# A change to a kernel

A Trainium2 kernel in Tile. Each change is traced through the code before it is run; then its result is given, and at the end why.

## The inputs

From the reference program:

~~~python
D_MODEL = 1024
BATCH = 1
SEQ = 512
DEPTH = 2
GRID_W = 64
CTX_LEN = 256
CONV_W = 1024
CONV_K = 3
N_HEADS = 8
N_KV_HEADS = 2
HEAD_DIM = 128
GROUP = N_HEADS // N_KV_HEADS
Q_BLOCK = 128
ROPE_THETA = 10000.0
ROPE_AXIS_DIM = HEAD_DIM // 2
ROPE_PAIRS = ROPE_AXIS_DIM // 2
ATTN_SCALE = HEAD_DIM ** -0.5
GLA_HEADS = 4
GLA_DK = D_MODEL // 2
GLA_DV = D_MODEL
GLA_DKH = GLA_DK // GLA_HEADS
GLA_DVH = GLA_DV // GLA_HEADS
GLA_RANK = 16
GLA_TAU = 16.0
GLA_CHUNK = 64
N_BRANCH = 3
EPS = 1e-6
IN_SPLITS = (CONV_W, CONV_W, CONV_W, CONV_W,
             N_HEADS * HEAD_DIM, N_KV_HEADS * HEAD_DIM, N_KV_HEADS * HEAD_DIM,
             N_HEADS * HEAD_DIM,
             GLA_DK, GLA_DK, GLA_DV, GLA_RANK, GLA_RANK, GLA_DV,
             N_BRANCH * D_MODEL)
IN_WIDTH = sum(IN_SPLITS)
kernel_name = "hybrid_conv_gqa_gla_prefix_dit"
_drawn_inputs = setup_inputs
def setup_inputs(seed: int = 0) -> dict:
    key = jax.random.key(seed)
    ks = jax.random.split(key, 24)
    n = jax.random.normal
    f32 = jnp.float32
    return {
        "x": n(ks[0], (BATCH, SEQ, D_MODEL), f32),
        "c": n(ks[1], (BATCH, D_MODEL), f32),
        "ctx": n(ks[2], (BATCH, CTX_LEN, D_MODEL), f32),
        "c_ctx": n(ks[3], (D_MODEL,), f32),
        "w_ada": n(ks[4], (DEPTH, D_MODEL, 3 * D_MODEL), f32) * D_MODEL ** -0.5,
        "b_ada": 0.02 * n(ks[5], (DEPTH, 3 * D_MODEL), f32),
        "g_pre": 1.0 + 0.02 * n(ks[6], (DEPTH, D_MODEL), f32),
        "g_post": 1.0 + 0.02 * n(ks[7], (DEPTH, D_MODEL), f32),
        "w_in": n(ks[8], (DEPTH, D_MODEL, IN_WIDTH), f32) * D_MODEL ** -0.5,
        "conv_w": n(ks[9], (DEPTH, CONV_K, CONV_W), f32) * CONV_K ** -0.5,
        "q_norm_g": 1.0 + 0.02 * n(ks[10], (DEPTH, HEAD_DIM), f32),
        "k_norm_g": 1.0 + 0.02 * n(ks[11], (DEPTH, HEAD_DIM), f32),
        "w_decay_fwd": n(ks[12], (DEPTH, GLA_RANK, GLA_DK), f32) * GLA_RANK ** -0.5,
        "b_decay_fwd": 0.01 * n(ks[13], (DEPTH, GLA_DK), f32),
        "w_decay_bwd": n(ks[14], (DEPTH, GLA_RANK, GLA_DK), f32) * GLA_RANK ** -0.5,
        "b_decay_bwd": 0.01 * n(ks[15], (DEPTH, GLA_DK), f32),
        "gla_norm_g": 1.0 + 0.02 * n(ks[16], (DEPTH, GLA_DVH), f32),
        "w_br_conv": n(ks[17], (DEPTH, CONV_W, D_MODEL), f32) * CONV_W ** -0.5,
        "w_br_attn": n(ks[18], (DEPTH, N_HEADS * HEAD_DIM, D_MODEL), f32) * (N_HEADS * HEAD_DIM) ** -0.5,
        "w_br_gla": n(ks[19], (DEPTH, GLA_DV, D_MODEL), f32) * GLA_DV ** -0.5,
        "b_gate": 0.02 * n(ks[20], (DEPTH, N_BRANCH * D_MODEL), f32),
        "w_out": n(ks[21], (DEPTH, D_MODEL, D_MODEL), f32) * D_MODEL ** -0.5,
    }
def setup_inputs(seed=0):
    import zlib
    import numpy as np
    out = dict(_drawn_inputs(seed))
    spreads = {}
    factors = {'g_post': 3.634,
     'q_norm_g': 8.0,
     'k_norm_g': 8.0,
     'b_decay_fwd': 8.0,
     'b_decay_bwd': 8.0,
     'gla_norm_g': 8.0,
     'b_gate': 8.0}
    for name, (base, spread) in spreads.items():
        noise = np.random.default_rng([zlib.crc32(name.encode()), seed]).standard_normal(out[name].shape)
        drawn = base * np.exp(spread * noise) if base else spread * noise
        out[name] = __import__('jax').numpy.asarray(drawn.astype(out[name].dtype))
    for name, factor in factors.items():
        out[name] = (out[name] * factor).astype(out[name].dtype)
    return out
~~~

## The kernel

This version passes the check below. Parts that the changes do not touch are left out, as marked.

~~~python
from contextlib import ExitStack
import numpy as np
import concourse.bass as bass
import concourse.tile as tile
from concourse import mybir
from concourse._compat import with_exitstack
F32 = mybir.dt.float32
F32R = mybir.dt.float32r
BF16 = mybir.dt.bfloat16
U8 = mybir.dt.uint8
AF = mybir.ActivationFunctionType
ALU = mybir.AluOpType
AX = mybir.AxisListType
P = 128
D = 1024
NK = D // P
NLAT, NCTX = 512, 256
NT = NLAT + NCTX
DEPTH = 2
HD = 128
# ... lines 21 to 24 left out
O_Q, O_K, O_V, O_ZA = 4096, 5120, 5376, 5632
O_GQ, O_GK, O_GV, O_RF, O_ZG, O_MG = 6656, 7168, 7680, 8704, 8736, 9760
V_PRE, V_ADA, V_GATE, V_CONV, V_DF, V_DB, V_GN, V_N = 0, 8, 24, 48, 72, 76, 80, 82
PARTS = ((0, 0), (0, 1), (1, 0))
# ... lines 29 to 35 stand in the diff
    "q_ctx": (2400, 1500), "q": (1500, 1500), "q_rope": (2500, 2500), "q_rot": (2500, 2500), "q_tr0": (5000, 5000),
    "q_tr1": (1500, 1950), "values": (1000, 1000), "weights": (1500, 1500), "scores": (2000, 2500),
    "g_r": (1920, 2400), "g_q": (1500, 1500), "g_parts": (0, 0), "g_decays": (1000, 1000), "g_k": (1500, 1500),
# ... lines 39 to 43 left out
class Unit:
    def __init__(self, load, prep=None, ring="raw", out="hl", ns=1460.0):
        self.load, self.prep, self.ring, self.out, self.ns = load, prep, ring, out, ns
# ... lines 47 to 53 stand in the diff
def weave(main, side):
    total, want = sum(s.cost for s in main), sum(s.lat for s in side)
    scale = total / max(want, 1e-9)
    out, i, done, need = [], 0, 0.0, 0.0
    for s in side:
        need += s.lat * scale
        while i < len(main) and done + 1e-6 < need:
            done += main[i].cost
            out.append(main[i])
            i += 1
        out.append(s)
    return out + main[i:]
@with_exitstack
def trunk(ctx, tc, T, out):
# ... lines 68 to 70 left out
    dram = ctx.enter_context(tc.tile_pool(name="dram", bufs=1, space=bass.MemoryType.DRAM))
    ctx.enter_context(tc.manual_schedule())
    def H(dt=F32, name="h"):
        return pool.tile([P, NT], dt, tag="H", bufs=16, name=name)
    def G(dt=F32, name="g"):
        return pool.tile([P, NT], dt, tag="G", bufs=13, name=name)
    def M(dt=F32, name="m"):
        return pool.tile([P, NT], dt, tag="M", bufs=2, name=name)
    def L(dt=F32, name="l"):
        return pool.tile([P, 512], dt, tag="L", bufs=3, name=name)
    def small(shape, name, bufs=2, dt=F32):
# ... lines 82 to 86 left out
    mm, act, dve, pl = nc.tensor.matmul, nc.scalar, nc.vector, nc.gpsimd
    load = nc.sync.dma_start
    def tt(o, a, b, op, e=dve):
        e.tensor_tensor(out=o, in0=a, in1=b, op=op)
# ... lines 91 to 96 stand in the diff
    mhalf = pool.tile([P, 1], F32, name="mhalf")
    cst = pool.tile([P, NK, 32], F32, name="cst")
    mod = pool.tile([P, 512], F32, name="mod")
    def new_raw():
        return pool.tile([P, 1024], F32, tag="raw", bufs=RAW_BUFS, name="raw")
    def tr(o, i, n=P):
        nc.tensor.transpose(o, i, ident[:n, :n])
    def rstd_of(ms, n):
        r = small([P, 12], "rstd", bufs=3)[:, :n]
        tt(r, ms, mhalf.to_broadcast([P, n]), ALU.pow, pl)
# ... lines 107 to 116 left out
    def unit(w, cols, k0, nk, split=True):
        n = nk * sum(c[1] for c in cols)
        def start(u):
            u.raw = new_raw()
            rv = u.raw[:, :n].rearrange("p (k c) -> p k c", k=nk)
            at = 0
            for c0, cw in cols:
                load(out=rv[:, :, at:at + cw], in_=w[k0 * P:(k0 + nk) * P, c0:c0 + cw].rearrange("(k p) c -> p k c", p=P))
                at += cw
# ... lines 126 to 133 stand in the diff
        return [unit(w, cols, 0, 4), unit(w, cols, 4, 4)]
    def new_h():
        return pool.tile([P, 2 * NT], F32R, tag="hT", bufs=NK, name="hT")
# ... lines 137 to 148 left out
        if kb in hTa:
# ... lines 150 to 155 left out
    def gemm_a(ps, w, src, kbs=range(NK)):
        for kb in kbs:
# ... lines 158 to 161 left out
        for kb in range(NK):
# ... lines 163 to 166 left out
    def col_steps(u, src, ntok, evac, before=None, side=False):
        st = {}
        c = (24 * (216 + (109 if ntok > NLAT else 0))) / 4
        halves = ((0, NLAT), (NLAT, NT)) if side else ((0, HN), (HN, NT))
        segs = [slice(*x) for x in halves] if ntok > NLAT else [slice(0, ntok)]
        def piece(i):
# ... lines 173 to 180 left out
            gemm_a(st["ps"], u.val, src, range(2 * i, 2 * i + 2))
# ... lines 182 to 185 left out
    def pair_units(wa, ca, wb, cb):
        raws, val = [], {}
        def start(u, w, c0):
            u.raw = new_raw()
            load(out=u.raw.rearrange("p (k c) -> p k c", k=NK), in_=w[:, c0:c0 + P].rearrange("(k p) c -> p k c", p=P))
# ... lines 191 to 202 stand in the diff
            tt(blocks(b, 0), blocks(b, 0), blocks(b, 1), ALU.add, pl)
            tt(blocks(a, 0), blocks(b, 0), blocks(a, 0), ALU.subtract, pl)
            tt(blocks(a, 1), blocks(a, 1), blocks(a, 0), ALU.subtract, pl)
# ... lines 206 to 227 stand in the diff
    def pair_steps(wa, ca, wb, cb, evac):
        up, us, ua, u1, ud, val = pair_units(wa, ca, wb, cb)
        st = {}
        qs, rest = range(NQ), range(2 * NQ, NK)
        half = lambda kb, t: [hTa[kb][:, s, t * HN:(t + 1) * HN] for s in range(2)]
        even, odd = [2 * q for q in qs], [2 * q + 1 for q in qs]
        lo, up_ = slice(0, HN), slice(HN, NT)
        def product(name, ks, xs, more=None):
            ps = psB()[:, :HN]
            todo = [(val[name](k), x) for k, x in zip(ks, xs)]
            if more is not None:
                todo += [(val[more[0]](k), half(k, more[1])) for k in rest]
# ... lines 240 to 271 left out
    def small_vectors(l, vec, start=None):
# ... lines 273 to 288 left out
            v = pool.tile([P, V_N], F32, tag="vec", bufs=2, name="vec")
# ... lines 290 to 298 left out
    def ada_unit(l, cols, kb):
        def go(u):
            raw = new_raw()
# ... lines 302 to 305 left out
    def ada_rows(l, cols, r0s):
        us = [ada_unit(l, cols, kb) for kb in range(NK)]
# ... lines 308 to 321 left out
    def to_columns(vec, k0, nk, r0s, c0, rows):
        pt = psB()
# ... lines 324 to 342 left out
        us, st = [], {}
        for k0, nk in ((0, 3), (3, 3), (6, 2)):
# ... lines 345 to 377 left out
        act.copy(out=gb[t, j], in_=pb)
# ... lines 379 to 405 left out
        act.copy(out=ht[:, 0, :], in_=hf)
# ... lines 407 to 411 left out
    def attention(l, nq, u_dram, z_d=None, z_done=()):
        w = T["w_in"][l]
        S = []
# ... lines 415 to 471 left out
        def burst_out(st, n, heads, extra=None):
            ps, tbs = st["ps"][n]
# ... lines 474 to 481 left out
        for g in range(2):
            kv, K = {}, {}
            us = units_b(w, [(O_K + g * HD, HD), (O_V + g * HD, HD)])
            def take_v(ps, tbs, K=K):
# ... lines 486 to 488 left out
                src = ps[:, :n * 256].rearrange("p (b c) -> p b c", c=256)[:, :, P:]
                hi, lo = (t[:, tbs[0] * P:(tbs[0] + n) * P].rearrange("p (b c) -> p b c", c=P) for t in K["v"])
# ... lines 491 to 502 left out
            for hp in range(2):
                h0 = g * 4 + hp * 2
# ... lines 505 to 522 left out
                def scores(n, Q=Q, K=K):
                    j, tp = n["j"], n["tp"]
                    n["pe"] = []
                    for tb in (2 * tp, 2 * tp + 1):
                        ps = psA()
                        qs = slice(tb * P, (tb + 1) * P)
                        k0 = 0 if tp < 2 else NLAT
# ... lines 530 to 532 left out
                        mx, nmx, sm, rs = (small([P, 1], s, bufs=4) for s in ("mx", "nmx", "sm", "rs"))
# ... lines 534 to 538 left out
                def weights(n, h0=h0):
                    tp = n["tp"]
                    blocks = range(6) if tp < 2 else range(4, 6)
                    k0 = blocks[0] * P
                    n["pT"] = []
                    n["U"] = L(name="uo")
                    if z_d is not None:
                        h = h0 + n["j"]
                        assert h in z_done
                        load(out=n["U"][:, 256:], in_=z_d[h * P:(h + 1) * P, tp * 256:(tp + 1) * 256])
                    for i0 in range(0, len(blocks), 3):
                        pt = psA()
                        nb = min(3, len(blocks) - i0)
                        for qi in range(2):
                            for i in range(nb):
                                kc = slice(blocks[i0 + i] * P, (blocks[i0 + i] + 1) * P)
                                tr(pt[:, i * 256 + qi * P:i * 256 + (qi + 1) * P], n["pe"][qi][0][:, kc])
                        hl = (G(F32R, name="pThi"), G(F32R, name="pTlo"))
                        sub_parts(hl[0][:, :nb * 256], hl[1][:, :nb * 256], pt[:, :nb * 256])
                        n["pT"].append(hl)
                def normal(n):
# ... lines 560 to 566 stand in the diff
                    po = psB()
                    for i, kb in enumerate(blocks):
                        for z, (a, b) in enumerate(PARTS):
                            mm(po[:, :256], lhsT=K["v"][a][:, kb * P:(kb + 1) * P],
                               rhs=n["pT"][i // 3][b][:, (i % 3) * 256:(i % 3 + 1) * 256],
                               start=(i == 0 and z == 0), stop=(i == len(blocks) - 1 and z == 2))
                    U = n["U"][:, :256]
                    if z_d is not None:
                        tt(U, po[:, :256], n["U"][:, 256:], ALU.mult)
                    else:
                        act.copy(out=U, in_=po[:, :256])
                    h = h0 + n["j"]
                    later.append(lambda: load(out=u_dram[h * P:(h + 1) * P, tp * 256:(tp + 1) * 256], in_=U))
                ns = [{"j": j, "tp": tp} for j in range(2) for tp in range(nq // 256)]
                for i in range(len(ns) + 2):
                    if i >= 2:
                        S.append(Step(lambda n=ns[i - 2], f=values: f(n), cost=2000, lat=slack("values")))
                    if 1 <= i <= len(ns):
                        S.append(Step(lambda n=ns[i - 1], f=weights: f(n), cost=1300, lat=slack("weights")))
                    if i < len(ns):
                        def sn(n=ns[i], f=scores, g_=normal):
                            f(n)
                            g_(n)
# ... lines 590 to 596 stand in the diff
        S = []
        R = {}
        def load_r(u):
            u.raw = new_raw()
            pl.memset(u.raw, 0.0)
            rv = u.raw.rearrange("p (k c) -> p k c", k=NK)
            for i in range(3):
                load(out=rv[:, :, 32 * i:32 * i + 32], in_=w[:, O_RF:O_RF + 32].rearrange("(k p) c -> p k c", p=P))
        ur = Unit(load_r, lambda u: split_unit(u, 1024, NK))
        def evac_r(ps, st):
            R["r"] = G(F32R, name="rT")
# ... lines 608 to 615 left out
        Hds = [{} for _ in range(4)]
        S.append(Step(lambda: decay_weights(0, Hds[0])))
        S += side_cols(ur, NT, evac_r, slack("g_r"))
        heads = []
        def decay_weights(h, Hd):
            raw = L(name="wdr")[:96, :256].rearrange("p (d c) -> p d c", d=2)
            pl.memset(raw, 0.0)
            for d, name in enumerate(("w_decay_fwd", "w_decay_bwd")):
                for i in range(3):
                    r0 = 32 * i + 16 * d
                    load(out=raw[r0:r0 + 16, d, :], in_=T[name][l][:, h * P:(h + 1) * P])
            Hd["wraw"] = raw
        def decay_parts(Hd):
            wd = G(F32R, name="wd")[:96, :256].rearrange("p (d c) -> p d c", d=2)
            raw = Hd["wraw"]
# ... lines 631 to 657 left out
        for h in range(4):
# ... lines 659 to 665 left out
            def v_burst(us, tbs, big, Hd=Hd):
# ... lines 667 to 671 left out
                at = 0
# ... lines 673 to 763 left out
                            dve.scalar_tensor_tensor(out=new, in0=Hd["S"][d][c], scalar=Hd["tot"][:, d, c:c + 1],
                                                     in1=ps[:, o:o + 256], op0=ALU.mult, op1=ALU.add)
                        Hd["S"][d][order[d][i + 1]] = new
            def outs(cp, Hd=Hd, v_of=v_of):
                ps = psA()
                ss = small([P, 2], "sso", bufs=3)
                for i in range(2):
                    c = 2 * cp + i
# ... lines 772 to 776 left out
                    for z, (a, b) in enumerate(terms):
                        mm(ps[:, i * 256:(i + 1) * 256], lhsT=a[:, cs], rhs=b, start=(z == 0), stop=(z == len(terms) - 1))
# ... lines 779 to 809 stand in the diff
            S += side_cols(unit_a(w, O_GK + h * HD), NT, evac_k, slack("g_k"))
            S.append(Step(lambda Hd=Hd: decays2(Hd), lat=slack("g_decays2")))
            uv = units_b(w, [(O_GV + h * DVH, DVH)])
            S.append(Step(diagonal, cost=1000, lat=slack("g_diag")))
            for lev in range(7):
                S.append(Step(lambda lev=lev, f=level: f(lev), cost=1000, lat=slack("g_lev0" if lev == 0 else "g_lev")))
# ... lines 816 to 819 left out
            if h == 3:
                S[-1].last_h = True
# ... lines 822 to 829 stand in the diff
            ncp = nqb // 2
            for i in range(ncp + 2):
                if i >= 2:
# ... lines 833 to 838 stand in the diff
            S = []
        return heads
    def conv_y(l, nq, vec, sink, kbs=range(NK)):
        w = T["w_in"][l]
        segs = [(0, NLAT)] + ([(NLAT, NT)] if nq > NLAT else [])
        S = []
        for kb in kbs:
# ... lines 846 to 848 left out
            def evac_c(ps, st, c=c):
                c["u"] = H(name="u")
# ... lines 851 to 857 left out
            def taps(i, c=c, tap=tap):
# ... lines 859 to 861 left out
                    pl.tensor_scalar(out=c["cv"][:, :nq], in0=u[:, :nq], scalar1=tap(1), scalar2=None, op0=ALU.mult)
                cv = c["cv"]
# ... lines 864 to 866 left out
            def evac_z(ps, st, c=c):
                sz = c["u"] = M(name="sz")
# ... lines 869 to 871 left out
            def evac_b(ps, st, c=c, kb=kb):
                cv = c["cv"]
                for x, p in ps:
                    tt(cv[:, x], cv[:, x], p, ALU.mult)
                y = c["u"]
                tt(y[:, :nq], cv[:, :nq], y[:, :nq], ALU.mult)
                sink(kb, y)
            for o, f in ((O_CC, evac_c), (O_CX, evac_x), (O_CZ, evac_z), (O_CB, evac_b)):
                steps = col_steps(unit_a(w, o + kb * P), src_h, nq, f, side=nq > NLAT and o in (O_CC, O_CX))
                if o == O_CZ and kb > 0:
                    for i, s_ in enumerate(steps):
                        s_.fn = (lambda g=s_.fn, i=i, t_=taps: (g(), t_(i)))
                elif o == O_CZ:
# ... lines 885 to 891 stand in the diff
        def conv_pairs(kb):
            c = {}
# ... lines 894 to 900 stand in the diff
                if i == 0:
                    c["cv"] = H(name="cv")
                    pl.tensor_scalar(out=c["cv"], in0=u, scalar1=tap(1), scalar2=None, op0=ALU.mult)
                cv = c["cv"]
                for a, b in ((0, NLAT), (NLAT, NT))[i - 2:i - 1] if i >= 2 else ():
                    for o, x, w_ in ((cv[:, a + 1:b], u[:, a:b - 1], tap(0)), (cv[:, a:b - 1], u[:, a + 1:b], tap(2))):
                        dve.scalar_tensor_tensor(out=o, in0=x, scalar=w_, in1=o, op0=ALU.mult, op1=ALU.add)
            def evac_zb(z, d):
# ... lines 909 to 916 stand in the diff
                zb[i].fn = (lambda g=zb[i].fn, i=i: (g(), taps(i)))
            return pair_steps(w, O_CC + kb * P, w, O_CX + kb * P, evac_cx) + zb
        def act_pairs(off, dst, func, bias_at=None, done=None):
            S = []
            for kb in range(0, NK, 2):
                def evac(c, d, kb=kb):
                    e = H(name="e2")
                    bias = (lambda k: {}) if bias_at is None else (
                        lambda k: {"bias": vec["v"][:, bias_at + k:bias_at + k + 1]})
                    act.activation(out=e, in_=d, func=func, **bias(kb + 1))
                    act.activation(out=c, in_=c, func=func, **bias(kb))
                    exp_table()
                    store(dst[rows(kb), :], c)
                    store(dst[rows(kb + 1), :], e)
                    if done is not None:
                        done.extend((kb, kb + 1))
                S += pair_steps(w, off + kb * P, w, off + (kb + 1) * P, evac)
# ... lines 934 to 940 stand in the diff
            load(out=u.raw, in_=src[kb * P:(kb + 1) * P, :])
        return [Unit(lambda u, kb=kb: start(u, kb), lambda u: Y.append(split_to(u.raw, NT)), out="now", ns=1100.0) for kb in range(NK)]
    def behind(before, us, products, cost):
        g = [Step(lambda: None, [u], cost) for u in us]
        p = products
        S = before[:-4] + [g[0], before[-4], g[1], before[-3], g[2], before[-2], g[3], before[-1]]
        S += [p[0], p[4], g[4], g[5], p[1], p[5], g[6], g[7], p[2], p[6], p[3], p[7]]
        return S + p[8:]
    def split_to(src, n, where=None):
        where = where or H
        hi, lo = where(F32R, name="hi"), where(F32R, name="lo")
        sub_parts(hi[:, :n], lo[:, :n], src)
        return hi, lo
    def gated_y(l, nq, off, u_dram, Y):
        S = []
        for kb in range(NK):
# ... lines 957 to 959 left out
            def evac(ps, st):
                sz = M(name="sz")
# ... lines 962 to 966 left out
    def branch(l, nq, br, wname, Y, vec, mg_dram, sg_d=None):
        def src_y(kb, c):
            return [t[:, c] for t in Y[kb]]
        S = []
        for nb in range(NK):
# ... lines 972 to 980 left out
            def before(st, c=c, rows=rows, tile_of=tile_of):
# ... lines 982 to 984 left out
                if br > 0:
                    st["m"] = tile_of(name="m")
                    load(out=st["m"][:, :nq], in_=mg_dram[br - 1][rows, :nq])
            def evac_y(ps, st, c=c, rows=rows):
                sg = c["sg"]
                for x, p in ps:
                    tt(sg[:, x], sg[:, x], p, ALU.mult)
                if br > 0:
                    tt(sg[:, :nq], sg[:, :nq], st["m"][:, :nq], ALU.add)
                later.append(lambda: load(out=mg_dram[br][rows, :nq], in_=sg[:, :nq]))
            if sg_d is None:
                S += col_steps(unit_a(T["w_in"][l], O_MG + br * D + nb * P), src_h, nq, evac_g)
            S += col_steps(unit_a(T[wname][l], nb * P), src_y, nq, evac_y, before)
# ... lines 998 to 1004 stand in the diff
                sz[kb] = H(name="sz")
                act.activation(out=sz[kb][:, :nq], in_=ps[0][1], func=AF.Silu)
            early += col_steps(unit_a(w, O_ZG + kb * P), src_h, nq, evac_z)
        for nb in range(NK):
            def evac_g(ps, st, nb=nb):
                sg[nb] = H(name="sg")
# ... lines 1011 to 1032 stand in the diff
                pl.dma_start(out=st["m"][:, :nq], in_=mg_dram[1][nb * P:(nb + 1) * P, :nq])
                if sg_d is not None:
                    sg[nb] = G(name="sg")
                    load(out=sg[nb], in_=sg_d[nb * P:(nb + 1) * P, :])
            def evac_y(ps, st, nb=nb):
                t = sg[nb]
                for x, p in ps:
                    tt(t[:, x], t[:, x], p, ALU.mult)
# ... lines 1041 to 1048 stand in the diff
        S = []
        o0, gb, fl = {}, {}, {}
        ps0 = {}
        u0 = [unit(w, [(0, 512)], 2 * i, 2) for i in range(4)]
        u1 = [unit(w, [(512, 512)], 2 * i, 2) for i in range(4)]
        def prep_wo(u):
            rv = u.raw.rearrange("p (k c) -> p k c", k=2)
            u.val = []
            for k in range(2):
                b = h_base[2 * u1.index(u) + k] = new_h()
# ... lines 1059 to 1063 left out
        def first(i):
# ... lines 1065 to 1126 left out
        at = {(3, 1): (0, 4), (4, 0): (4, 8), (4, 1): (8, 12), (5, 0): (12, 16)}
# ... lines 1128 to 1142 left out
    prog = []
# ... lines 1144 to 1153 left out
        load(out=ident, in_=T["ident"])
# ... lines 1155 to 1161 left out
        a = pool.tile([P, V_N], F32, tag="vec", bufs=2, name="avec")[:, :24]
# ... lines 1163 to 1178 left out
    def set_masks(l0, l1):
        n = (l1 - l0) * P
        raw = M(name="mraw")[:, :n]
        pl.dma_start(out=raw, in_=T["masks"][:, l0:l1, :].rearrange("p l t -> p (l t)"))
        pl.tensor_copy(out=masks[:, l0:l1, :].rearrange("p l t -> p (l t)"), in_=raw)
    def h_steps(t, kbs, vec, on_dve=False):
        tbs = (4, 5) if t else (0, 1, 2, 3)
        st, S = {"dve": 1} if on_dve else {}, []
        for kb in kbs:
            S.append(Step(lambda kb=kb: make_h(kb, [xn[tb] for tb in tbs], t, vec, st)))
            S.append(Step(lambda kb=kb: make_h_low(kb, t, st)))
        return S
    x0T = {}
# ... lines 1192 to 1198 stand in the diff
        if kb % 2:
            act.copy(out=f, in_=ps[:, :NT])
        else:
            dve.tensor_copy(out=f, in_=ps[:, :NT])
    def first_h(q, vec):
        f, T_ = x0T, {}
        def scaled():
            for kb in (2 * q, 2 * q + 1):
                for t, c in ((0, slice(0, NLAT)), (1, slice(NLAT, NT))):
                    sc, sh = vec["sc"][:, t, kb:kb + 1], vec["sh"][:, t, kb:kb + 1]
                    dve.tensor_scalar(out=f[kb][:, c], in0=f[kb][:, c], scalar1=sc, scalar2=sh, op0=ALU.mult, op1=ALU.add)
                act.copy(out=hTa[kb][:, 0, :], in_=f[kb])
        def sums():
# ... lines 1212 to 1218 left out
            lo, up = slice(0, HN), slice(HN, NT)
# ... lines 1220 to 1223 left out
        def low():
            for kb in (2 * q, 2 * q + 1):
                tt(hTa[kb][:, 1, :], f[kb], hTa[kb][:, 0, :].bitcast(F32), ALU.subtract)
        def parts():
            for i in (2, 1, 3, 4):
                if q < NQ:
                    v = H(F32R, name="tx").rearrange("p (s n) -> p s n", s=2)
                    sub_parts(v[:, 0, :], v[:, 1, :], T_[i])
                    TX[i][q] = [v[:, 0, :], v[:, 1, :]]
        return [Step(scaled), Step(sums), Step(low), Step(parts)]
    def zipped(*lists):
        return [s for group in zip(*lists) for s in group]
# ... lines 1236 to 1239 left out
    sv = small_vectors(0, v0, pl.dma_start)
    prog += [Step(setup, cost=3500.0)]
    tbs = (0, 1, 2, 3, 4, 5)
    prog += [Step(lambda tb=tb: load_x0(tb), cost=1460.0) for tb in tbs[:4]]
    quarters = [ada_quarter(q, v0) for q in range(4)]
    prog[-1].opens = list(quarters[0][0][0].units)
    def norm_steps(tbs):
        S = []
        for i in range(len(tbs) + 1):
            if i < len(tbs):
                S.append(Step(lambda tb=tbs[i]: norm_x0(tb)))
            if i > 0:
                S.append(Step(lambda tb=tbs[i - 1]: scale_x0(tb)))
        return S
# ... lines 1254 to 1260 stand in the diff
        vec = vecs[l]
        u_att = dram.tile([D, NT], F32, name=f"u_att{l}")
        u_gla = dram.tile([D, NT], F32, name=f"u_gla{l}")
        mg_dram = [dram.tile([D, NT], F32, name=f"mg{l}_{b}") for b in range(2)]
        merged = []
        Ya, Yb = [], []
        keep = lambda kb, y, Ya=Ya, nq=nq: Ya.append(split_to(y[:, :nq], nq))
        y_d = [dram.tile([D, NT], F32, name=f"sp{i}") for i in range(6)] if l == 0 else None
        if l == 0:
            keep = lambda kb, y, dst=y_d[0]: later.append(lambda: load(out=dst[:P, :], in_=y))
        conv = conv_y(l, nq, vec, keep, range(1) if l == 0 else range(NK))
        z_done = []
        att = attention(l, nq, u_att, y_d[4] if l == 0 else None, z_done)
        C, X, Z = conv[:4], conv[4:8], conv[8:12]
        if l == 0:
# ... lines 1276 to 1282 stand in the diff
        else:
            hs = lagged(h_steps(0, range(NK), vec))
# ... lines 1285 to 1326 stand in the diff
            prog += w_out(l, (0, 1, 2, 3), merged, xn, [])
    units, last_use, hold = [], {}, {}
    for i, s in enumerate(prog):
        if s.opens:
            for u in s.opens:
                hold[id(u)] = i + 1
        for u in s.units:
# ... lines 1334 to 1380 stand in the diff
        for f in pending:
            f()
# ... lines 1383 to 1397 left out
        same = (i[:, None] // (2 * m)) == (i[None, :] // (2 * m))
# ... lines 1399 to 1421 left out
~~~

## The check

Each version is built for the chip and then run in the instruction-level simulator with its race detector on. The run must end, and the outputs must be finite and agree with the reference within bounds. A version can fail by a data race, a semaphore race, a deadlock, NaN or inf, wrong values, a read of memory that it has not written, or a refusal by the build. The simulator fills memory that was never written with NaN and refuses most reads of bytes that still belong to an earlier tile. Tile gives a tile its slot at its first write; tiles of one tag take their slots in the order in which the code first writes them, while other ready work may be reordered; a deadlock over slots is found when the kernel is built. The race detector takes semaphore waits and drains, with what follows from them, as order. Queue order serves between TensorE's matmuls and transposes, except in the row-tile case below; on another engine it does not order a compute instruction's write after an earlier compute instruction's read, whatever the distance. It also counts as data races, when nothing orders them, two engines on one PSUM bank and 32-partition quadrant, reads included; two matmuls from different row tiles of one tiling mode into one bank and quadrant; and two Pool instructions in which different Q7 cores both read or both write the same 16 partitions, the cores being counted from each operand's start partition. A wait on an engine's compute instruction covers its earlier compute instructions. Most reads of SBUF or PSUM bytes last written under another tensor's name are refused, padding included.

## Change 1, to the kernel above

~~~diff
--- before.py
+++ after.py
@@ -29,7 +29,8 @@
 RAW_BUFS, HL_BUFS = 4, 4
 LOAD_NS = 3500.0
 SETTLE_NS = 2500.0
-AHEAD = {"raw": RAW_BUFS, "G": 4, "hl": HL_BUFS, "wo": 4, "s1": 1, "now": 99, "none": 99}
+REST_NS = 1000.0
+AHEAD = {"raw": RAW_BUFS, "G": 5, "hl": HL_BUFS, "wo": 4, "s1": 1, "now": 99, "none": 99}
 HN, NQ = NT // 2, 3
 SLACK = {
     "kv_ctx": (2400, 1500), "kv": (1500, 1200), "k_rope": (1000, 2000), "k_rot": (2500, 2500), "k_tr": (4000, 4000),
@@ -47,7 +48,7 @@
         self.raw = self.val = None
         self.until = self
         self.follows, self.wait = None, 0.0
-        self.done = -1e9
+        self.done, self.prepped, self.split, self.rest = -1e9, False, False, None
 class Step:
     def __init__(self, fn, units=(), cost=1.0, lat=0.0, opens=()):
         self.fn, self.units, self.cost, self.lat, self.opens = fn, list(units), cost, lat, opens
@@ -91,6 +92,9 @@
     def sub_parts(hi, lo, src):
         act.copy(out=hi, in_=src)
         tt(lo, src, hi.bitcast(F32), ALU.subtract)
+    def halves(hi, lo, src):
+        act.copy(out=hi, in_=src)
+        return lambda: tt(lo, src, hi.bitcast(F32), ALU.subtract)
     ident = pool.tile([P, P], F32, name="ident")
     masks = pool.tile([P, 7, P], U8, name="masks")
     one = pool.tile([P, 1], F32, name="one")
@@ -126,8 +130,8 @@
         return Unit(start, (lambda u: split_unit(u, n, nk)) if split else None)
     def split_unit(u, n, nk):
         hl = pool.tile([P, 2, 1024], F32R, tag="hl", bufs=HL_BUFS, name="hl")
-        sub_parts(hl[:, 0, :n], hl[:, 1, :n], u.raw[:, :n])
         u.val = [hl[:, s, :n].rearrange("p (k c) -> p k c", k=nk) for s in range(2)]
+        return halves(hl[:, 0, :n], hl[:, 1, :n], u.raw[:, :n])
     def unit_a(w, c0):
         return unit(w, [(c0, P)], 0, NK)
     def units_b(w, cols):
@@ -191,12 +195,12 @@
             raws.append(u.raw)
         def blocks(raw, k):
             return raw[:, :NQ * 256].rearrange("p (q two c) -> p q two c", q=NQ, two=2)[:, :, k, :]
-        def split(n, raw):
+        def split(name, n, raw):
             hl = pool.tile([P, 2, 1024], F32R, tag="hl", bufs=HL_BUFS, name="hl")
-            sub_parts(hl[:, 0, :n], hl[:, 1, :n], raw[:, :n])
-            return lambda kb: [hl[:, s, kb * P:(kb + 1) * P] for s in range(2)]
+            val[name] = lambda kb: [hl[:, s, kb * P:(kb + 1) * P] for s in range(2)]
+            return halves(hl[:, 0, :n], hl[:, 1, :n], raw[:, :n])
         def prep_p(u):
-            val["p"] = split(1024, raws[0])
+            return split("p", 1024, raws[0])
         def prep_sums(u):
             a, b = raws
             r = slice(NQ * 256, 1024)
@@ -206,22 +210,26 @@
             if NQ < 4:
                 tt(a[:, r], a[:, r], b[:, r], ALU.subtract, pl)
         def prep_a(u):
-            val["a"] = split(1024, raws[0])
+            return split("a", 1024, raws[0])
         def prep_s1(u):
             a, b = raws
             s1 = pool.tile([P, 2, NQ * P], F32R, tag="s1", bufs=1, name="s1")
             v = lambda i: s1[:, i, :].rearrange("p (q c) -> p q c", q=NQ)
-            sub_parts(v(0), v(1), blocks(b, 0))
-            tt(blocks(b, 0), blocks(b, 1), blocks(a, 0), ALU.subtract, pl)
             val["s1"] = lambda q: [s1[:, s, q * P:(q + 1) * P] for s in range(2)]
+            low = halves(v(0), v(1), blocks(b, 0))
+            def rest():
+                low()
+                tt(blocks(b, 0), blocks(b, 1), blocks(a, 0), ALU.subtract, pl)
+            return rest
         def prep_d(u):
-            val["d"] = split(1024, raws[1])
+            return split("d", 1024, raws[1])
         up = Unit(lambda u: start(u, wa, ca), prep_p)
         us = Unit(lambda u: start(u, wb, cb), prep_sums, out="none")
         ua = Unit(lambda u: None, prep_a, ring="none", ns=0.0)
         u1 = Unit(lambda u: None, prep_s1, ring="none", out="s1", ns=0.0)
         ud = Unit(lambda u: None, prep_d, ring="none", ns=0.0)
         up.until, us.until = u1, ud
+        us.follows, u1.follows = up, ua
         ua.follows, ua.wait = us, 6000.0
         ud.follows, ud.wait = u1, 4000.0
         return up, us, ua, u1, ud, val
@@ -560,7 +568,7 @@
                     k0 = 0 if n["tp"] < 2 else NLAT
                     for pe, sm, rs in n["pe"]:
                         dve.reciprocal(out=rs, in_=sm)
-                        dve.tensor_scalar(out=pe[:, k0:], in0=pe[:, k0:], scalar1=rs, scalar2=None, op0=ALU.mult)
+                        act.activation(out=pe[:, k0:], in_=pe[:, k0:], func=AF.Copy, scale=rs)
                 def values(n, K=K, h0=h0):
                     tp = n["tp"]
                     blocks = range(6) if tp < 2 else range(4, 6)
@@ -590,7 +598,7 @@
                         S.append(Step(sn, cost=1950, lat=slack("scores")))
         return S
     later = []
-    def gla(l, nq, u_dram, vec, sz):
+    def gla(l, nq, u_dram, vec, sz, z_d=None, z_done=()):
         w = T["w_in"][l]
         slack = lambda name: SLACK[name][l]
         nqb = nq // P
@@ -779,31 +787,45 @@
                 for i in range(2):
                     square_sum(ps[:, i * 256:(i + 1) * 256], ss[:, i:i + 1])
                 Hd["o", cp] = (ps, rstd_of(mean_eps(ss, 2, DVH), 2))
-            def scaled(cp, Hd=Hd):
+            def scaled(cp, Hd=Hd, h=h):
                 ps, r = Hd["o", cp]
                 o = L(name="on")
                 for i in range(2):
                     dve.tensor_scalar(out=o[:, i * 256:(i + 1) * 256], in0=ps[:, i * 256:(i + 1) * 256],
                                       scalar1=r[:, i:i + 1], scalar2=None, op0=ALU.mult)
                 Hd["on", cp] = o
+                if z_d is not None:
+                    assert 2 * h + 1 in z_done
+                    Hd["z", cp] = L(name="zg")
+                    load(out=Hd["z", cp].rearrange("p (j t) -> p j t", j=2),
+                         in_=z_d[2 * h * P:(2 * h + 2) * P, cp * 256:(cp + 1) * 256].rearrange("(j p) t -> p j t", p=P))
             def out_tr(cp, Hd=Hd, h=h):
                 pt, o = psB(), Hd["on", cp]
                 for j in range(2):
                     for i in range(2):
                         tr(pt[:, (2 * j + i) * P:(2 * j + i + 1) * P], o[:, i * 256 + j * P:i * 256 + (j + 1) * P])
-                if h == 3:
+                if z_d is not None:
+                    if h == 3 and cp == 0:
+                        for j in range(2):
+                            sz[6 + j] = G(name="y")
+                    for j in range(2):
+                        y = sz[6 + j][:, cp * 256:(cp + 1) * 256] if h == 3 else o[:, j * 256:(j + 1) * 256]
+                        dve.scalar_tensor_tensor(out=y, in0=pt[:, j * 256:(j + 1) * 256], scalar=vec["v"][:, V_GN + j:V_GN + j + 1],
+                                                 in1=Hd["z", cp][:, j * 256:(j + 1) * 256], op0=ALU.mult, op1=ALU.mult)
+                elif h == 3:
                     for j in range(2):
                         z = sz[6 + j][:, cp * 256:(cp + 1) * 256]
                         dve.scalar_tensor_tensor(out=z, in0=pt[:, j * 256:(j + 1) * 256], scalar=vec["v"][:, V_GN + j:V_GN + j + 1],
                                                  in1=z, op0=ALU.mult, op1=ALU.mult)
+                else:
+                    for j in range(2):
+                        act.activation(out=o[:, j * 256:(j + 1) * 256], in_=pt[:, j * 256:(j + 1) * 256], func=AF.Copy,
+                                       scale=vec["v"][:, V_GN + j:V_GN + j + 1])
+                if h == 3:
                     return
-                U = o
-                for j in range(2):
-                    act.activation(out=U[:, j * 256:(j + 1) * 256], in_=pt[:, j * 256:(j + 1) * 256], func=AF.Copy,
-                                   scale=vec["v"][:, V_GN + j:V_GN + j + 1])
                 later.append(lambda: load(
                     out=u_dram[2 * h * P:(2 * h + 2) * P, cp * 256:(cp + 1) * 256].rearrange("(j p) t -> p j t", p=P),
-                    in_=U.rearrange("p (j t) -> p j t", j=2)))
+                    in_=o.rearrange("p (j t) -> p j t", j=2)))
             S.append(Step(lambda Hd=Hd: decay_parts(Hd), lat=slack("g_parts")))
             S += side_cols(unit_a(w, O_GQ + h * HD), nq, evac_q, slack("g_q"))
             S.append(Step(lambda h=h, Hd=Hd: decays(h, Hd), cost=700, lat=slack("g_decays")))
@@ -822,8 +844,6 @@
             S.append(Step(finals, lat=slack("g_fin")))
             S.append(Step(key_tr, cost=1300, lat=slack("g_ktr")))
             S.append(Step(q_finals, lat=slack("g_qfin")))
-            if h < 3:
-                S.append(Step(lambda h=h: decay_weights(h + 1, Hds[h + 1]), lat=0))
             S.append(Step(lambda f=states: f(0, 2), cost=1730, lat=slack("g_st0")))
             S.append(Step(lambda f=states: f(2, 4), cost=1730, lat=slack("g_st1")))
             S.append(Step(lambda f=states: f(4, 5), cost=870, lat=slack("g_st2")))
@@ -833,6 +853,8 @@
                     S.append(Step(lambda cp=i - 2, f=out_tr: f(cp), cost=450, lat=slack("g_outtr")))
                 if 1 <= i <= ncp:
                     S.append(Step(lambda cp=i - 1, f=scaled: f(cp), lat=slack("g_scaled")))
+                if i == ncp and h < 3:
+                    S.append(Step(lambda h=h: decay_weights(h + 1, Hds[h + 1]), lat=0))
                 if i < ncp:
                     S.append(Step(lambda cp=i, f=outs: f(cp), cost=2600, lat=slack("g_outs")))
             heads.append(S)
@@ -885,7 +907,7 @@
                     steps[3].fn = (lambda g=steps[3].fn, t_=taps: (g(), [t_(i) for i in range(4)]))
                 S += steps
         return S
-    def first_projections(vec, y_d, sg_d, z_d, z_done):
+    def first_projections(vec, y_d, sg_d, z_d, z_done, zg_done):
         w = T["w_in"][0]
         store = lambda dst, src: later.append(lambda: load(out=dst, in_=src))
         rows = lambda kb: slice(kb * P, (kb + 1) * P)
@@ -894,7 +916,7 @@
             def tap(t):
                 return vec["v"][:, V_CONV + t * 8 + kb:V_CONV + t * 8 + kb + 1]
             def evac_cx(u, d):
-                tt(u, d, u, ALU.mult)
+                tt(u, d, u, ALU.mult, pl)
                 c["u"] = u
             def taps(i):
                 u = c["u"]
@@ -909,8 +931,8 @@
                 cv = c["cv"]
                 act.activation(out=z, in_=z, func=AF.Silu)
                 exp_table()
-                tt(cv, d, cv, ALU.mult)
-                tt(cv, cv, z, ALU.mult)
+                tt(cv, d, cv, ALU.mult, pl)
+                tt(cv, cv, z, ALU.mult, pl)
                 store(y_d[rows(kb), :], cv)
             zb = pair_steps(w, O_CZ + kb * P, w, O_CB + kb * P, evac_zb)
             for i in range(4):
@@ -934,7 +956,7 @@
             return S
         conv = sum((conv_pairs(kb) for kb in range(1, NK)), [])
         gates = [act_pairs(O_MG + b * D, sg_d[b], AF.Sigmoid, V_GATE + 8 * b) for b in range(3)]
-        return conv, gates, [act_pairs(O_ZA, z_d[0], AF.Silu, done=z_done), act_pairs(O_ZG, z_d[1], AF.Silu)]
+        return conv, gates, [act_pairs(O_ZA, z_d[0], AF.Silu, done=z_done), act_pairs(O_ZG, z_d[1], AF.Silu, done=zg_done)]
     def load_y(src, Y):
         def start(u, kb):
             u.raw = new_raw()[:, :NT]
@@ -998,7 +1020,7 @@
         return S
     def branch_c(l, nq, u_dram, vec, mg_dram, merged, sz, sg_d=None, z_d=None):
         w = T["w_in"][l]
-        sg, Y = {}, {}
+        sg, Y, u = {}, {}, {}
         early, gating, rest = [], [], []
         for kb in range(NK):
             def evac_z(ps, st, kb=kb):
@@ -1011,22 +1033,20 @@
                 act.activation(out=sg[nb][:, :nq], in_=ps[0][1], func=AF.Sigmoid,
                                bias=vec["v"][:, V_GATE + 16 + nb:V_GATE + 17 + nb])
             early += col_steps(unit_a(w, O_MG + 2 * D + nb * P), src_h, nq, evac_g)
+        def fetch(kb):
+            u[kb] = (M if z_d is None else G)(name="u")
+            load(out=u[kb][:, :nq], in_=u_dram[kb * P:(kb + 1) * P, :nq])
+            if z_d is not None:
+                sz[kb] = u[kb]
         def gate(kb):
-            u = (M if z_d is None else G)(name="u")
-            load(out=u[:, :nq], in_=u_dram[kb * P:(kb + 1) * P, :nq])
-            if z_d is not None:
-                load_sz(kb)
-            tt(sz[kb][:, :nq], sz[kb][:, :nq], u[:, :nq], ALU.mult)
-        def load_sz(kb):
-            sz[kb] = G(name="sz")
-            load(out=sz[kb], in_=z_d[kb * P:(kb + 1) * P, :])
+            tt(sz[kb][:, :nq], sz[kb][:, :nq], u[kb][:, :nq], ALU.mult)
         def parts(kb):
             v = new_h().rearrange("p (s n) -> p s n", s=2)
             Y[kb] = v[:, 0, :], v[:, 1, :]
             sub_parts(v[:, 0, :nq], v[:, 1, :nq], sz[kb][:, :nq])
         def src_y(kb, c):
             return [t[:, c] for t in Y[kb]]
-        gating = [[Step(lambda kb=kb: gate(kb)), Step(lambda kb=kb: parts(kb))] for kb in range(NK)]
+        gating = [[Step(lambda f=f, kb=kb: f(kb)) for f in (fetch, gate, parts)] for kb in range(NK)]
         for nb in range(NK):
             def before(st, nb=nb):
                 st["m"] = (M if z_d is None else G)(name="m")
@@ -1041,8 +1061,6 @@
                 tt(st["m"][:, :nq], t[:, :nq], st["m"][:, :nq], ALU.add)
                 merged.append(split_to(st["m"][:, :nq], nq))
             rest += col_steps(unit_a(T["w_br_gla"][l], nb * P), src_y, nq, evac_y, before)
-        if z_d is not None:
-            early = [Step(lambda kb=kb: load_sz(kb)) for kb in (6, 7)]
         return early, gating, rest
     def w_out(l, order, merged, xn, h_ctx):
         w = T["w_out"][l]
@@ -1192,7 +1210,7 @@
     def raw_h(kb):
         h_base[kb] = new_h()
         h_views(kb, 0)
-        f = x0T[kb] = (M if kb < 2 else G)(name="x0T")
+        f = x0T[kb] = (M if kb < 2 else H if kb < 6 else G)(name="x0T")
         ps = psA()
         for tb in range(6):
             tr(ps[:, tb * P:(tb + 1) * P], xn[tb][kb // 4][:, (kb % 4) * P:(kb % 4 + 1) * P])
@@ -1254,7 +1272,7 @@
     ctx_loads = [Step(lambda tb=tb: load_x0(tb), cost=1460.0) for tb in tbs[4:]]
     prog += ctx_loads
     quarters[0][0][0].cost = 5000.0
-    prog += norm_steps(tbs) + [Step(lambda kb=kb: raw_h(kb)) for kb in range(NK)] + sv[:1]
+    prog += norm_steps(tbs) + [Step(lambda kb=kb: raw_h(kb)) for kb in range(4)] + sv[:1]
     h0 = [first_h(q, v0) for q in range(4)]
     for l in range(DEPTH):
         nq = NT if l == 0 else NLAT
@@ -1276,7 +1294,7 @@
             (q0, f0), (q1, f1), (q2, f2), (q3, f3) = quarters
             split = lambda u: Step(lambda: None, u[0].units)
             ctx_loads[-1].opens = C[0].units
-            prog += q0 + [f0] + h0[0][:1] + [split(C)] + h0[0][1:]
+            prog += q0 + [Step(lambda kb=kb: raw_h(kb)) for kb in range(4, NK)] + [f0] + h0[0][:1] + [split(C)] + h0[0][1:]
             prog += [C[0], split(X)] + q1 + [X[0], split(Z), f1] + h0[1] + [Z[0], C[1]] + q2 + [X[1], f2] + h0[2] + [Z[1], C[2]]
             prog += q3 + [X[2], f3] + h0[3] + [sv[1], Z[2], C[3], X[3], Z[3]]
             prog += [Step(lambda: set_masks(0, 4)), Step(lambda: set_masks(4, 7))]
@@ -1285,42 +1303,44 @@
             prog += [att.pop(0)] + hs[:6] + [C[0]] + hs[6:8] + [X[0]] + hs[8:10] + [C[1]] + hs[10:12] + [X[1]] + hs[12:14] + [C[2]] + hs[14:] + [X[2], C[3], X[3]] + Z
         conv = conv[12:]
         sz = {}
-        heads = gla(l, nq, u_gla, vec, sz)
+        zg_done = []
+        heads = gla(l, nq, u_gla, vec, sz, *((y_d[5], zg_done) if l == 0 else ()))
         mods_next = []
         if l < DEPTH - 1:
             nv = vecs[l + 1]
             mods_next += small_vectors(l + 1, nv) + ada_half(l + 1, 0, nv) + ada_half(l + 1, 1, nv)
         mods_next += gate_rows(l)
         if l == 0:
-            pairs, gates, paths = first_projections(vec, y_d[0], y_d[1:4], y_d[4:], z_done)
+            pairs, gates, paths = first_projections(vec, y_d[0], y_d[1:4], y_d[4:], z_done, zg_done)
             early, gating, rest = branch_c(l, nq, u_gla, vec, mg_dram, merged, sz, y_d[3], y_d[5])
-            first = behind(gates[0] + gates[1] + paths[1] + gates[2], load_y(y_d[0], Ya),
+            first = behind(gates[0] + gates[1] + gates[2], load_y(y_d[0], Ya),
                            branch(l, nq, 0, "w_br_conv", Ya, vec, mg_dram, y_d[1]), 1500.0)
             last = branch(l, nq, 1, "w_br_attn", Yb, vec, mg_dram, y_d[2])
-            main = behind(weave(conv + paths[0] + pairs + first, mods_next), load_y(u_att, Yb), last, 2500.0)
+            main = behind(weave(conv + paths[0] + paths[1] + pairs + first, mods_next), load_y(u_att, Yb), last, 2500.0)
             for s in main:
                 s.cost = max(s.cost, 1.0)
             side = att + sum(heads, [])
-            side.insert(len(side) - 12, early[0])
-            side.insert(len(side) - 12, early[1])
             woven = weave(main, side)
-            at = 2 + next(i for i, s in enumerate(woven) if getattr(s, "last_h", False))
-            for kb in range(6):
-                for g in gating[kb]:
-                    woven.insert(at, g)
-                    at += 3
-            prog += woven + [gating[6][1], rest[0], rest[4], gating[7][1]] + zipped(rest[1:4], rest[5:8]) + rest[8:]
+            at = 1 + next(i for i, s in enumerate(woven) if getattr(s, "last_h", False))
+            tail = woven[at:]
+            extra = [x for i in range(8) for x in (([gating[i][0]] if i < 6 else []) + ([gating[i - 2][2]] if i >= 2 else []))]
+            woven = woven[:at]
+            for i, x in enumerate(extra):
+                woven += tail[:2] + [x]
+                tail = tail[2:]
+            prog += woven + tail + [gating[6][2], rest[0], rest[4], gating[7][2]] + zipped(rest[1:4], rest[5:8]) + rest[8:]
         else:
             early, gating, rest = branch_c(l, nq, u_gla, vec, mg_dram, merged, sz)
             prog += weave(conv + branch(l, nq, 0, "w_br_conv", Ya, vec, mg_dram), att + heads[0])
             main = weave(gated_y(l, nq, O_ZA, u_att, Yb) + branch(l, nq, 1, "w_br_attn", Yb, vec, mg_dram) + early[:32], mods_next)
             late = early[32:]
             for kb in range(6):
-                late.insert(4 + 5 * kb, gating[kb][0])
-            late.insert(len(late) - 2, gating[0][1])
+                late.insert(2 + 5 * kb, gating[kb][0])
+                late.insert(5 + 5 * kb, gating[kb][1])
+            late.insert(len(late) - 2, gating[0][2])
             prog += weave(main + late, sum(heads[1:], []))
-            prog += [gating[kb][1] for kb in range(1, 4)] + [rest[0], rest[4]] + [gating[4][1], gating[5][1]]
-            prog += [rest[1], rest[5], gating[6][1], gating[7][1], rest[2], rest[6], rest[3], rest[7]] + rest[8:]
+            prog += [gating[kb][2] for kb in range(1, 4)] + [rest[0], rest[4]] + [gating[4][2], gating[5][2]]
+            prog += [rest[1], rest[5], gating[6][2], gating[7][2], rest[2], rest[6], rest[3], rest[7]] + rest[8:]
         if l < DEPTH - 1:
             prog += w_out(l, (4, 5, 0, 1, 2, 3), merged, xn, h_steps(1, range(NK), nv))
         else:
@@ -1334,47 +1354,65 @@
             if id(u) not in last_use:
                 units.append(u)
             last_use[id(u)] = i
+    line = [u for u in units if u.prep and u.out != "now"]
     n_load = n_prep = 0
-    index = {id(u): n for n, u in enumerate(units)}
     def live(i, ring):
         n = 0
-        for k, u in enumerate(units[:n_load]):
+        for u in units[:n_load]:
             if u.ring == ring:
-                n += (index[id(u.until)] >= n_prep) if u.prep else (last_use[id(u)] >= i)
-            if u.prep and u.out == ring and k < n_prep:
+                n += (not u.until.split) if u.prep else (last_use[id(u)] >= i)
+            if u.prepped and u.out == ring:
                 n += last_use[id(u)] >= i
         return n
     clock, settled, ends = 0.0, 0, []
-    dma, arrival = 0.0, {}
-    def advance(i, need):
+    dma = 0.0
+    def finish(u):
+        if u.rest:
+            u.rest()
+        u.rest, u.split, u.done = None, True, clock
+    def prepare(u):
+        u.rest, u.prepped, u.done = u.prep(u), True, clock
+        if not u.rest:
+            finish(u)
+    def advance(i, needed):
         nonlocal n_load, n_prep, settled, dma
+        for u in units[:n_load]:
+            if u.rest and clock >= u.done + REST_NS:
+                finish(u)
+        must = max([line.index(u) for u in needed if u in line], default=-1)
         moved = True
         while settled < i and ends[settled] + SETTLE_NS <= clock:
             settled += 1
         while moved:
             moved = False
-            if n_load < len(units) and live(i, units[n_load].ring) < AHEAD[units[n_load].ring] and first_ok(units[n_load], i):
-                units[n_load].load(units[n_load])
-                dma = max(dma, clock) + units[n_load].ns
-                arrival[n_load] = dma + LOAD_NS
+            if n_load < len(units) and live(i, units[n_load].ring) < AHEAD[units[n_load].ring] and i >= hold.get(id(units[n_load]), 0):
+                u = units[n_load]
+                u.load(u)
+                dma = max(dma, clock) + u.ns
+                u.arrival = dma + LOAD_NS
                 n_load += 1
                 moved = True
-            if n_prep < n_load:
-                u = units[n_prep]
-                due = n_prep <= need or (u.out != "now" and clock >= arrival[n_prep] and (not u.follows or clock >= u.follows.done + u.wait))
-                if not u.prep or (due and live(i if n_prep <= need else settled, u.out) < AHEAD[u.out]):
-                    if u.prep:
-                        u.prep(u)
-                    u.done = clock
+            if n_prep < len(line) and line[n_prep] in units[:n_load]:
+                u = line[n_prep]
+                due = n_prep <= must or (clock >= u.arrival and (not u.follows or (u.follows.split and clock >= u.follows.done + u.wait)))
+                if due and live(i if n_prep <= must else settled, u.out) < AHEAD[u.out]:
+                    if u.follows and not u.follows.split:
+                        finish(u.follows)
+                    prepare(u)
                     n_prep += 1
                     moved = True
-    def first_ok(u, i):
-        return i >= hold.get(id(u), 0)
+                    if n_prep <= must:
+                        finish(u)
+        for u in needed:
+            if u.prep and not u.prepped and u.out == "now":
+                prepare(u)
+            if u.rest:
+                finish(u)
     for i, s in enumerate(prog):
         if i > 0:
-            advance(i, max([index[id(u)] for u in s.units], default=-1))
+            advance(i, s.units)
         pending, later[:] = list(later), []
-        assert all(index[id(u)] < n_prep for u in s.units), i
+        assert all(u in units[:n_load] and (u.split or not u.prep) for u in s.units), i
         s.fn()
         clock += s.cost
         ends.append(clock)
~~~

### Trace

**Step 1. The hunks, in order.**
- `AHEAD["G"]` goes 4 to 5; `REST_NS` is new. `Unit` gains `prepped`, `split`, `rest`.
- `halves` does the high copy now and returns the low subtraction. `split_unit` and the pair `split` return it; `prep_s1` returns `rest`.
- `us.follows, u1.follows = up, ua` is added.
- `normal`: the scaling of `pe` moves from DVE to ACT.
- `gla`: `z_d`, an L tile "zg", two G tiles "y", `decay_weights` moved later.
- `first_projections`: three multiplies move to Pool; `zg_done` is new.
- `branch_c`: `gate` becomes `fetch`, `gate`, `parts`; `load_sz` is gone.
- `raw_h`: tags M/H/G; kb 4 to 7 are issued after `q0`.
- Layer assembly: `paths[1]` is earlier, gating steps are placed anew.
- The emitter: `line`, `finish`, `prepare`, a new `advance`.

**Step 2. Can a matmul read the low half before it is written?** The hl tile is [P, 2, 1024]; half 0 is written in `prepare`, half 1 by `u.rest`. A step's units pass through `for u in needed: ... if u.rest: finish(u)`, and the assertion demands `u.split or not u.prep`. The low half is therefore emitted before `s.fn()`, and Tile orders the read after it.

**Step 3. Can the raw bytes change before a delayed subtraction?** In a pair, `prep_sums` overwrites a = raws[0], while `up`'s low half still reads a.
- On the timed path, `us` needs `u.follows.split`. On the forced path, `finish(u.follows)` runs first. Either puts the low half ahead of the sums.
- `ua` reads the final a. `u1`'s rest reads blocks(b,0) in `low()` and only then overwrites it with b1 - a0.
- `ud` follows `u1`, so the new b is complete when it is copied.
- `live` counts a raw while `not u.until.split`; `up.until` is u1 and `us.until` is ud. A fifth load cannot be emitted ahead of a pending reader. The order of ua before u1 in `line` rests on step unit lists that are left out. `up.until, us.until = u1, ud` fits the order up, us, ua, u1, ud.

**Step 4. Can the emitter get stuck or fail its assertion?** `line` drops the "now" units. At step i with a "now" unit needed, must = -1. Loads go in first-use order, so every unit ahead of it was needed at a step before i, or at i. Those are already split, except pair raws still waiting for u1 or ud: at most two of the four slots. The load fits, and the final loop prepares it. `Y.append(...)` returns None, so `finish` runs at once. The return value of the ada unit's prep, if it has one, is on left-out lines.

**Step 5. `normal` on ACT.** `act.activation(out=pe, in_=pe, func=AF.Copy, scale=rs)` takes a [P,1] SBUF scale. The Trainium skill's ScalarE page allows per-partition pointer scales and lists copy as present in every table set. The reciprocal on DVE precedes it as a tracked cross-engine dependency.

**Step 6. Pool multiplies: is an operand in PSUM?** The Trainium skill's PSUM page says GpSimd cannot touch PSUM. `u`, `cv` (H) and `z` are SBUF: z is activated in place, and its counterpart c is stored by DMA. `d` comes from lines left out. `product` takes `psB()[:, :HN]`, one 384-column piece per half, while `d` is used whole at 768 columns in `tt(cv, d, cv, ...)`. Such a tile is assembled from separate products, which points to SBUF. It remains an inference. All operands begin at partition 0, so each Q7 core keeps to its own partitions.

**Step 7. L tag, three slots.** Layer 0 has ncp = 3.
- i=1: scaled(0) writes on0, zg0; two live.
- i=2: out_tr(0) reads both and queues the store of on0. scaled(1) writes on1, zg1. zg0 is free, on0 waits for its store: three live, and none needs on0's slot.
- i=3: out_tr(1), scaled(2) gives on2, zg2. on1's store is emitted after scaled's body at the latest. decay_weights then takes wdr: on2, zg2, wdr, three.
- i=4: out_tr(2) frees zg2, and on2 waits for its store; the next head's `decay_parts` reads wdr.

Moving `decay_weights` from before `states` is what makes this fit. Other L users in left-out main steps cannot be counted.

**Step 8. Contents of zg and y.** `z_d` is y_d[5], and paths[1] stores into `z_d[1]` of `y_d[4:]`, the same tensor. Is it stored before the first load? `assert 2 * h + 1 in z_done` guards emission. paths[1] stands directly after conv and paths[0] in main, while gla comes after all of attention on the side. In `out_tr`, four transposes read o before `scalar_tensor_tensor` overwrites it. That op has one PSUM input, pt, and zg in SBUF, as the rules allow. The y tiles receive columns 0-255, 256-511, 512-767, all of nq. gating[6][2] and gating[7][2] run after them.

**Step 9. Layer 0 gating.** u_gla now holds gated rows, so `sz[kb] = u[kb]` without `gate` is the same product. Extras run f0, f1, f2, p0, f3, p1, f4, p2, f5, p3, p4, p5: at most three fetched G tiles, against a pair per kb before. Rows for kb < 6 belong to heads 0 to 2, finished before head 3's `last_h`. p0, the first `new_h`, follows eight tail steps, past the side's last src_h use.

**Step 10. Layer 1 gating.** Inserting at 2+5kb and 5+5kb gives e0 e1 F0 e2 e3 G0 e4 and so on; each fetch is gated before the next, so one M slot serves it. Does fetch(5) now precede head 2's stores? It follows 17 late pieces where it followed 24. `late` starts after about 128 of 160 equal pieces, so F5 sits near 90% of main; head 2 ends near two thirds of the side. All sz[kb] come from early[:32]. `late.insert(len(late) - 2, gating[0][2])` still has two src_h pieces after it, which read kb 4 to 7, not slot 0.

**Step 11. Start-up tags.** H holds x0T 2 to 5. TX takes 4 tiles each for q = 0, 1, 2. At q2 the TX tiles and x0T[4], x0T[5] together are at most 14 of 16, tiles on left-out lines not counted. evac_c's `u` comes after h0[3]. G carries two x0T instead of six, which leaves room for AHEAD 5. raw_h(4..7) precede h0[2] and h0[3], and also C, which needs hTa. If xn also sits in H, its tag being left out, it is last read by raw_h(7), before any TX.

**Step 12. Weighing.** No printed line leads to a failure. The riskiest new access is Pool's read of `d`, closed only by inference from its 768-column use; next is the L tag at exactly three slots, closed by the moved `decay_weights` line. The forecast is that the version passes.

Verdict before the run: it passes the check (chance of passing: 80 in 100).

### Result

The version passed the check. It also gave the right result on a Trainium2 chip.

## Why change 1 passed

A near version deadlocked:

~~~text
DeadlockException: Deadlock detected!
Tile zg_7871 (needed by I-7872, InstDMACopy from kernel.py::799) is waiting for a slot of tag 'L' of pool 'pool' (bufs=3); all of that tag's slots are held by on_7790, on_7868, wdr_7566.
If the tiles on a line above must be live at the same time, raise bufs= for their tag or give some of them another tag.
  line 1455, in kernel: with tile.TileContext(nc) as tc:
~~~

From that version to this one:

~~~diff
--- before.py
+++ after.py
@@ -230,4 +230,5 @@
         ud = Unit(lambda u: None, prep_d, ring="none", ns=0.0)
         up.until, us.until = u1, ud
+        us.follows, u1.follows = up, ua
         ua.follows, ua.wait = us, 6000.0
         ud.follows, ud.wait = u1, 4000.0
@@ -844,6 +845,4 @@
             S.append(Step(key_tr, cost=1300, lat=slack("g_ktr")))
             S.append(Step(q_finals, lat=slack("g_qfin")))
-            if h < 3:
-                S.append(Step(lambda h=h: decay_weights(h + 1, Hds[h + 1]), lat=0))
             S.append(Step(lambda f=states: f(0, 2), cost=1730, lat=slack("g_st0")))
             S.append(Step(lambda f=states: f(2, 4), cost=1730, lat=slack("g_st1")))
@@ -855,4 +854,6 @@
                 if 1 <= i <= ncp:
                     S.append(Step(lambda cp=i - 1, f=scaled: f(cp), lat=slack("g_scaled")))
+                if i == ncp and h < 3:
+                    S.append(Step(lambda h=h: decay_weights(h + 1, Hds[h + 1]), lat=0))
                 if i < ncp:
                     S.append(Step(lambda cp=i, f=outs: f(cp), cost=2600, lat=slack("g_outs")))
~~~

The place most likely to break is tag L, which has three slots. `scaled` now takes two tiles per call, "on" and "zg". The store of "on" goes through `later`, and its list is run only after the next step's `s.fn()`.

In the near version `decay_weights(h + 1, ...)` ran before `states`, so `wdr` stayed live until the next head's `decay_parts`. At `scaled(2)`, on1 still awaited its store, on2 took the slot that zg1 had left, and zg2 found none. That fits the message: `zg_7871` waits while `on_7790`, `on_7868` and `wdr_7566` hold the slots. That these are zg2, on1 and on2 is likely, since the message gives no trip. The load of zg stands in the code ahead of the store that would free on1.

Here the line `if i == ncp and h < 3:` places `decay_weights` after the last `scaled`. At `scaled(1)` the holders are on0, on1 and zg1. At `scaled(2)` they are on1, on2 and zg2. on1's store is emitted right after that body at the latest, so `wdr` takes its slot. The rule comes from the code (`bufs=3`, the `later` list) and from the message.

The trace in hindsight. Step 7 decided it: it counted at most three L tiles at any trip (two at the first) and named the moved `decay_weights` as the reason they fit, which the near version's deadlock confirms. Step 8 overstates one guard: `done.extend` runs in the same evac that only queues the stores in `later`, so the assertion would let a load through in the very next step, ahead of those stores; what keeps the order is that `paths[1]` stands early in main. The recounts hold: `p0` follows eight tail steps; fetch 5 in layer 1 follows 17 pieces, formerly 24; G carries two x0T tiles, formerly six.

Step 6 (that `d` is in SBUF) was an inference. Steps 3, 4, 9 and 11 leaned in part on left-out lines: unit order, the ada prep, the last `src_h` use, the tag of `xn`. The pass settles that the build and the race detector accept Pool reading `d`, the L count, and the start-up tags. The chip run adds a right result on hardware.

To carry over. When a change adds a second tile of a shared tag to a pipelined step, count the live tiles at each trip, including a long-lived tile written early and tiles whose store is deferred past the next step's body. Check where the long-lived tile is first written.
